# A change to a kernel

A Trainium2 kernel in raw Bass. Each change is traced through the code before it is run; then its result is given, and at the end why.

## The inputs

From the reference program:

~~~python
D_MODEL = 1024
BATCH = 1
SEQ = 512
DEPTH = 2
N_MIXERS = 2
N_CONV = (DEPTH + 1) // 2
N_ATTN = DEPTH // 2
CONV_WIDTH = 31
N_HEADS = 8
HEAD_DIM = D_MODEL // (2 * N_HEADS)
V_DIM = 2 * HEAD_DIM
Q_BLOCK = 128
NUM_BUCKETS = 32
MAX_EXACT = NUM_BUCKETS // 2
MAX_DISTANCE = 128
D_FF = int(math.ceil(8 * D_MODEL / 3 / 256) * 256)
PLE_DIM = 256
EPS = 1e-6
CHUNK = 64
A_HEADS = 8
A_HEAD_DIM = 64
A_WIDTH = A_HEADS * A_HEAD_DIM
IDX_HEADS = 8
IDX_DIM = 64
TOPK_MAX = 256
B_WIDTH = 512
B_GROUPS = 8
SHORT_CONV = 3
C_WIDTH = 512
POOL_WINDOWS = (2, 4, 8, 16)
C_GROUPS = len(POOL_WINDOWS)
C_GROUP_DIM = C_WIDTH // C_GROUPS
D_HEADS = 8
D_NOPE = 64
D_ROPE = 32
D_V = 64
Q_LORA = 384
KV_LORA = 256
ROPE_BASE = 10000.0
D_FF_2 = 2816
FFN_CONV = 3
LN_EPS = 1e-5
RMS_EPS = 1e-6
DN_ALPHA = (2 * DEPTH) ** 0.25
DN_BETA = (8 * DEPTH) ** -0.25
NEG = -1e30
EVEN_IN = sum(EVEN_SIZES)
EVEN_OUT = A_WIDTH + B_WIDTH
ODD_SIZES = (C_WIDTH, Q_LORA, KV_LORA, D_ROPE)
N_ODD = DEPTH // 2
def setup_inputs(seed=0):
    out = dict(first_inputs(seed))
    for name, value in second_inputs(seed + 1).items():
        if name != "x":
            out[name + "_2"] = value
    return out
def setup_inputs(seed=0):
    import zlib
    import numpy as np
    out = dict(_drawn_inputs(seed))
    spreads = {}
    factors = {'attn_lambda_k2': 2.992,
     'ple_norm_g': 3.713,
     'ada_b_2': 3.18,
     'ln_mix_g_2': 3.728,
     'ln_mix_b_2': 3.979,
     'ln_ffn_g_2': 3.982,
     'ln_ffn_b_2': 4.013,
     'q_norm_g_2': 8.0,
     'w_uq_2': 4.317,
     'kv_norm_g_2': 8.0}
    for name, (base, spread) in spreads.items():
        noise = np.random.default_rng([zlib.crc32(name.encode()), seed]).standard_normal(out[name].shape)
        drawn = base * np.exp(spread * noise) if base else spread * noise
        out[name] = __import__('jax').numpy.asarray(drawn.astype(out[name].dtype))
    for name, factor in factors.items():
        out[name] = (out[name] * factor).astype(out[name].dtype)
    return out
~~~

## The kernel

This version passes the check below. Parts that the changes do not touch are left out, as marked.

~~~python
import math
from contextlib import ExitStack
import concourse.bass as bass
import numpy as np
from concourse import mybir
F32 = mybir.dt.float32
F32R = mybir.dt.float32r
ALU = mybir.AluOpType
ACT = mybir.ActivationFunctionType
AX = mybir.AxisListType
P = 128
S = 512
D = 1024
DC = D // P
# ... lines 15 to 17 left out
HC = FC // 2
# ... lines 19 to 31 left out
QK_DIM = NOPE + ROPE
# ... lines 33 to 69 left out
    def stage(name, slots, tiles_of_slot, transfers=1):
# ... lines 71 to 81 left out
        for part in "ab":
# ... lines 83 to 118 left out
class Step:
    def __init__(self, first, counter=None, unroll=0):
        self.first, self.counter, self.unroll = first, counter, unroll
    def at(self, f):
        if self.counter is None:
            return f(self.first)
        return f(self.first) + self.counter * (f(self.first + self.unroll) - f(self.first))
def run_steps(engine, n, body, unroll=4, peel=0, tail=0):
    for j in range(min(peel, n)):
        body(Step(j))
    turns = (n - peel - tail) // unroll
# ... lines 130 to 133 left out
    else:
        turns = 0
# ... lines 136 to 143 left out
    def take(self, sem, n):
        return self.next(sem, n) - n
class Chain:
# ... lines 147 to 150 left out
    def begin(self, per):
        self.base += self.local
        self.local, self.per = 0, per
# ... lines 154 to 161 left out
    def __call__(self, instruction, open_=0):
# ... lines 163 to 165 left out
def build(nc, a, out):
    stages, landed_due, tiles_after, split_no, slot_width, hi_free = plan_slots()
    n_slots = len(slot_width)
    with ExitStack() as ctx:
# ... lines 170 to 182 left out
        u_hi, u_lo = sb("u_hi", DC * S, F32R), sb("u_lo", DC * S, F32R)
# ... lines 184 to 190 left out
        mod = sb("mod", 96)
        small = sb("small", 64)
        ada_rows = sb("ada_rows", 6 * D // TURN)
        norm_gain, norm_shift = sb("norm_gain", 3 * DC), sb("norm_shift", 3 * DC)
        ps = ctx.enter_context(nc.psum_tensor("ps", [P, 8, S], F32))
        bias_rows = nc.dram_tensor("bias_rows", [HEADS, 640], F32).ap()
        def chunk(t, c, n=1):
            return t[:, c * S:(c + n) * S]
# ... lines 199 to 201 left out
        def pcol(name, i=0):
            at = PARAM_AT[name] + i
            return par[:, at:at + 1]
# ... lines 205 to 263 left out
        def tap_diag(c, t):
            at = pe_base[c] + t
            src, at = (diag_early, at) if c < 5 else (diag_late, at - early_taps)
# ... lines 267 to 274 left out
        def even_k(g):
            return [rinv[0], rinv[1], sum1, sum2][g // 2] if g % 2 else chunk(act, E_K + g // 2)
# ... lines 277 to 283 stand in the diff
        pool_in = [act[:, 16 * S + g * POOLW:16 * S + (g + 1) * POOLW] for g in range(4)]
        lat = [arena[:, 3072 + i * S:3072 + (i + 1) * S] for i in range(5)]
# ... lines 286 to 302 left out
        tile_done = sem("tile_done")
# ... lines 304 to 308 left out
        half_chain = sem("half_chain")
# ... lines 310 to 325 left out
        rinv_done = sem("rinv_done")
        t_ready = sem("t_ready")
        hi_done = sem("hi_done")
        x_ready = sem("x_ready")
# ... lines 330 to 340 left out
        xn_ready = sem("xn_ready")
# ... lines 342 to 350 left out
        d_chain, a_chain = sem("d_chain"), sem("a_chain")
# ... lines 352 to 391 left out
        def _(sp):
# ... lines 393 to 398 left out
            def load(name, sources, unroll=4, only=None):
                k0, slots, _ = stages[name]
                def body(st):
                    s = (k0 + st.first) % RING
                    if k0 + st.first >= RING:
                        sp.wait_ge(tile_done, st.at(lambda j: tiles_after[k0 + j - RING]))
                    for dst, src in sources(st, raw[s]):
                        sp.dma_start(dst, src).then_inc(landed[s], 16)
# ... lines 407 to 493 left out
            sp.wait_ge(tile_done, stages["e_out"][2] + 1)
# ... lines 495 to 507 left out
        def _(pe):
# ... lines 509 to 511 left out
            def slot_of(name, st):
                k0 = stages[name][0]
                k = k0 + st.first
                pe.wait_ge(w_ready, st.at(lambda j: split_no[k0 + j]))
                return w_hi(k), w_lo[k % RING]
# ... lines 517 to 520 left out
            def open_tile(t0, st, per, i):
                t = lambda j: t0 + per * j + i
                pe.wait_ge(tile_used, st.at(lambda j: t(j) + 1))
                return ps[:, t(st.first) % BANKS]
            def product(bank, w, x, start, stop):
                pe.matmul(bank, w[0], x[0], start=start, stop=False)
                pe.matmul(bank, w[0], x[1], start=False, stop=False)
                return pe.matmul(bank, w[1], x[0], start=False, stop=stop)
            def halves(pair_, f):
                return f(pair_[0]), f(pair_[1])
            def xu(k):
                return chunk(u_hi, k), chunk(u_lo, k)
            def plain_cols(w, i, k):
                return halves(w, lambda t: t[:, k * 256 + i * P:k * 256 + (i + 1) * P])
# ... lines 535 to 541 stand in the diff
                def drained():
                    w = slot_of(name, Step(last))
                    banks = [open_tile(t0, Step(last), 2, i) for i in range(2)]
                    for k in range(DC):
                        for i in range(2):
                            if kc[i] == DC:
                                mm = product(banks[i], cols(w, i, k), x[i](k), k == 0, k == DC - 1)
                                if k == DC - 1:
                                    mm.then_inc(tile_done, 1)
                        if k < DC - 1:
                            mm.then_inc(x_free, 1)
                    if kc[1] < DC:
                        for k in range(kc[1]):
                            mm = product(banks[1], cols(w, 1, k), x[1](k), k == 0, k == kc[1] - 1)
                        mm.then_inc(tile_done, 1)
                def body(st):
                    w = slot_of(name, st)
                    for i in range(2):
                        bank = open_tile(t0, st, 2, i)
                        for k in range(kc[i]):
                            mm = product(bank, cols(w, i, k), x[i](k), k == 0, k == kc[i] - 1)
                        mm.then_inc(tile_done, 1)
                    if behind:
                        behind(st.first)
                if not wait:
                    run_steps(pe, stages[name][1], body, 4)
                    return
                for k in order:
                    if stat and k == order[-2]:
                        stat()
                    if k == order[-1] and kc[1] < DC:
                        for q in range(kc[1]):
                            product(banks[1], cols(w, 1, q), x[1](q), q == 0, q == kc[1] - 1)
                    pe.wait_ge(x_ready, n.next(x_ready))
                    if k == order[0]:
                        w = slot_of(name, Step(0))
                        banks = [open_tile(t0, Step(0), 2, i) for i in range(2)]
                    for i in range(2):
                        if kc[i] == DC:
# ... lines 581 to 600 stand in the diff
                x0 = n.take(x_ready, HC)
                def body(st):
                    w = slot_of(name, st)
                    bank = open_tile(t0, st, 1, 0)
                    for k in range(HC):
                        if k in (0, HC - 1):
                            pe.wait_ge(x_ready, x0 + (HC - 1 if k == 0 else HC))
                        mm = product(bank, halves(w, lambda t: t[:, k * P:(k + 1) * P]),
                                     (chunk(act_hi, k), chunk(act_lo, k)), k == 0, k == HC - 1)
                    mm.then_inc(tile_done, 1)
# ... lines 611 to 639 left out
            def values(name):
                t0 = stages[name][2]
                def body(st):
                    w = slot_of(name, st)
                    for i in range(2):
                        bank = open_tile(t0, st, 2, i)
                        for b in range(2):
                            for k in range(DC):
                                mm = product(bank[:, b * 256:(b + 1) * 256],
                                             halves(xu(k), lambda t: t[:, tok(2 * i + b)]),
                                             halves(w, lambda t: t[:, k * 256:(k + 1) * 256]), k == 0, k == DC - 1)
                        mm.then_inc(tile_done, 1)
# ... lines 652 to 713 left out
            def qkv_attention():
                G = HEADS
                first = stages["qk0"][2]
                x0 = n.take(x_ready, DC)
# ... lines 718 to 789 left out
                def stat(g):
# ... lines 791 to 842 left out
                for i in range(2):
# ... lines 844 to 846 left out
                    mm.then_inc(tile_done, 1)
                w = slot_of("wo", Step(3))
                banks = [open_tile(first_wo, Step(3), 2, i) for i in range(2)]
                for k in range(DC):
                    for i in range(2):
                        mm = product(banks[i], plain_cols(w, i, k), xu(k), k == 0, k == DC - 1)
                        if k == DC - 1:
                            mm.then_inc(tile_done, 1)
# ... lines 855 to 872 left out
                mm.then_inc(pe_taps_done, 1)
            stage_gemm("pw1", behind=lambda c: pe_taps(c - 1) if c else None)
# ... lines 875 to 881 stand in the diff
                    stage_down(f"down{i}{part}")
                pe.wait_ge(p_ready, i + 1)
                stage_gemm(f"ple{i}", (xu, lambda k: (chunk(p_hi, k), chunk(p_lo, k))), kc=(DC, 2), stat=rms_stat, drain=True)
# ... lines 885 to 895 left out
            mm.then_inc(tile_done, 1)
# ... lines 897 to 899 left out
            mm.then_inc(tile_done, 1)
# ... lines 901 to 914 left out
            stage_gemm("e_qk", wait=False)
            def gate_slot(j):
                t0 = stages["e_gate"][2]
                w = slot_of("e_gate", Step(j))
                for i in range(2):
# ... lines 920 to 922 left out
                    mm.then_inc(tile_done, 1)
            values("e_v")
            stage_gemm("e_conv", wait=False)
# ... lines 926 to 930 left out
            def gate_behind_scores():
                gate_slot(1)
                pe.wait_ge(tile_used, stages["e_out"][2] + BANKS)
            attention("dsa", gate_behind_scores)
# ... lines 935 to 941 stand in the diff
                for i in chunks:
                    pe.wait_ge(squared, n.next(squared))
                    pe.matmul(ps[:, 4 if i < 3 else 5], ones, sq[i % 2], start=i in (0, 3), stop=i in (2, 4)).then_inc(stat_done, 1)
            def behind_input(j):
                if j in (1, 2):
                    lat_stats((2 * j - 2, 2 * j - 1))
                if j == 3:
# ... lines 949 to 955 stand in the diff
                w = raw_slot("o_uq", j)
                for i in range(2):
                    bank = open_tile(t0, Step(j), 2, i)
                    for k in range(3):
                        mm = pe.matmul(bank, w[:, k * 256 + i * P:k * 256 + (i + 1) * P], lat[k], start=k == 0, stop=k == 2)
                    mm.then_inc(tile_done, 1)
# ... lines 962 to 965 left out
            for hd in range(HEADS):
# ... lines 967 to 969 left out
                mm.then_inc(tile_done, 1)
            for b in range(NB):
# ... lines 972 to 974 left out
                mm.then_inc(tile_done, 1)
            def pool_products():
# ... lines 977 to 979 left out
                for g in range(4):
                    bank = open_tile(t0, Step(0), 4, g)
                    pe.matmul(bank, w[:, g * P:(g + 1) * P], pool_in[g][:, 16:], start=True, stop=True).then_inc(tile_done, 1)
                pe.wait_ge(tile_used, stages["o_out"][2] + BANKS)
            pe.wait_ge(odd_ready, 1)
            attention("mla", pool_products)
# ... lines 986 to 992 stand in the diff
        def _(dve):
            n = Tally()
# ... lines 995 to 997 left out
            def read_tile(st, f):
                dve.wait_ge(tile_done, st.at(lambda j: f(j) + 1))
# ... lines 1000 to 1005 left out
            def sums_add(c, base):
# ... lines 1007 to 1011 left out
                else:
                    dve.tensor_tensor(sum2 if c == DC - 1 else square_sum_bank, square_sum_bank, sq[c % 2], ALU.add).then_inc(summed, 1)
            def low(t, hi, lo, count):
                dve.wait_ge(hi_done, count)
                dve.tensor_tensor(lo, t, hi.bitcast(F32), ALU.subtract).then_inc(x_ready, 1)
            def low_u(c, count, t=None):
                low(sq[c % 2] if t is None else t, chunk(u_hi, c), chunk(u_lo, c), count)
            def rms_apply(gain, gain_at):
                full = [ps[:, 6], ps[:, 7]]
                i0, x0 = n.take(hi_done, DC), n.take(x_ready, DC)
                n.take(t_ready, DC)
                dve.wait_ge(rinv_done, n.next(rinv_done))
                for c in range(DC + 1):
                    if c < DC:
                        if c >= 2:
                            dve.wait_ge(x_ready, x0 + c - 1)
                        dve.scalar_tensor_tensor(full[c % 2], chunk(h, c), pcol(gain, gain_at + c), ps[:, 5],
# ... lines 1029 to 1039 stand in the diff
                dve.wait_ge(mean_done, n.next(mean_done))
                dve.wait_ge(var_stat, n.next(var_stat))
                link(dve.scalar_tensor_tensor(var, var, 1.0 / D, rinv[1], ALU.mult, ALU.subtract))
                link(dve.tensor_scalar(var, var, 0.0, None, ALU.max))
                dve.sem_inc(var_done, 1)
                dve.wait_ge(mean_copied, n.next(mean_copied))
                for c in range(DC // 2):
                    link(dve.scalar_tensor_tensor(chunk(src, c), ps[:, 4], -1.0 / D, chunk(src, c), ALU.mult, ALU.add))
                dve.wait_ge(rinv_done, n.next(rinv_done))
                for c in range(DC):
# ... lines 1050 to 1056 stand in the diff
            def mixer_gains():
                for i, (name, at, sh) in enumerate((("ln_mix", 0, 24), ("ln_ffn", 0, 48), ("ln_mix", DC, 72))):
                    cut_ = slice(i * DC, (i + 1) * DC)
                    col = lambda s: par[:, PARAM_AT[f"{name}_{s}"] + at:PARAM_AT[f"{name}_{s}"] + at + DC]
                    scale_cols, shift_cols = mod[:, sh + 8:sh + 16], mod[:, sh:sh + 8]
                    link(dve.tensor_tensor(norm_gain[:, cut_], col("g"), scale_cols, ALU.mult))
                    link(dve.tensor_tensor(norm_shift[:, cut_], col("b"), scale_cols, ALU.mult))
                    link(dve.tensor_tensor(norm_shift[:, cut_], norm_shift[:, cut_], shift_cols, ALU.add))
                dve.sem_inc(gains_ready, 1)
            def residual(name, bias=None, gate=None, first=True, sums=True, scaled=False, gain=None, between=None):
# ... lines 1067 to 1076 left out
                def body(st):
# ... lines 1078 to 1081 left out
                    if ln:
                        g = mod[:, gate + st.first:gate + st.first + 1] if st.counter is None else \
                            mod[:, bass.ds(st.at(lambda j: gate + j), 1)]
                        if first:
                            t = act_tmp[st.first % 2]
                            link(dve.tensor_scalar(t, bank, g, None, ALU.mult))
                            dve.scalar_tensor_tensor(hc, hc, DN_ALPHA, t, ALU.mult, ALU.add).then_inc(tile_used, 1)
                        else:
                            dve.scalar_tensor_tensor(hc, bank, g, hc, ALU.mult, ALU.add).then_inc(tile_used, 1)
# ... lines 1091 to 1118 left out
                if gain:
                    i0, _ = n.take(hi_done, DC), n.take(x_ready, DC)
                    def operand_low(c):
                        dve.wait_ge(hi_done, i0 + c + 1)
                        dve.scalar_tensor_tensor(chunk(u_lo, c), chunk(h, c), pcol(gain[0], gain[1] + c), chunk(u_hi, c).bitcast(F32),
                                                 ALU.mult, ALU.subtract).then_inc(x_ready, 1)
# ... lines 1125 to 1172 left out
            def up_stage(i, part):
                t0 = stages[f"up{i}{part}"][2]
                a0, y0, i0, x0 = [n.take(s_, HC) for s_ in (act_done, t_ready, hi_done, x_ready)]
# ... lines 1176 to 1179 left out
                def body(st):
                    ada_link.step(st)
                    bank = read_tile(st, lambda j: t0 + 2 * j)
                    dve.tensor_tensor(act_tmp[st.first % 2], bank, rinv[0], ALU.mult).then_inc(gate_scaled, 1)
                    ada_step(i, st, jj)
                    bank = read_tile(st, lambda j: t0 + 2 * j + 1)
                    dve.wait_ge(act_done, st.at(lambda j: a0 + j + 1))
                    t = sq[st.first % 2]
                    dve.wait_ge(x_ready, st.at(lambda j: x0 + j))
                    dve.tensor_tensor(t, act_tmp[st.first % 2], bank, ALU.mult).then_inc(t_ready, 1)
                    dve.wait_ge(t_ready, st.at(lambda j: y0 + j + 1))
                    dve.sem_inc(tile_used, 2)
                    low(t, chunk_at(act_hi, st, lambda j: j), chunk_at(act_lo, st, lambda j: j), st.at(lambda j: i0 + j + 1))
# ... lines 1193 to 1198 left out
            def up_conv_stage(i, layer, part):
                t0 = stages[f"up{i}{part}"][2]
                a0, i0, x0 = n.take(act_done, 3 * HC), n.take(hi_done, HC), n.take(x_ready, HC)
                n.take(t_ready, HC)
                z = 0 if part == "a" else HC
                def body(st):
                    link.step(st)
                    par_ = st.first % 2
                    tiles = [(act_tmp[par_], z), (rinv[par_], FC + z)]
                    banks = [read_tile(st, lambda j: t0 + 2 * j), read_tile(st, lambda j: t0 + 2 * j + 1)]
                    dve.wait_ge(act_done, st.at(lambda j: a0 + 3 * j + 2))
                    for back in (1, 2):
                        for (y, at), bank in zip(tiles, banks):
                            spare = 0 if back == 2 and y is tiles[1][0] else 1
                            tap = pcol_at("ffn_conv_w", st, lambda j: layer * 132 + (at + j) * 3 + 2 - back)
                            link(dve.scalar_tensor_tensor(y[:, back:], bank[:, 0:S - back], tap, y[:, back:], ALU.mult, ALU.add), spare)
                    dve.sem_inc(h_ready, 1)
                    dve.sem_inc(tile_used, 2)
                    dve.wait_ge(act_done, st.at(lambda j: a0 + 3 * j + 3))
                    dve.wait_ge(x_ready, st.at(lambda j: x0 + j))
                    dve.tensor_tensor(sq[par_], act_tmp[par_], rinv[par_], ALU.mult).then_inc(t_ready, 1)
                    low(sq[par_], chunk_at(act_hi, st, lambda j: j), chunk_at(act_lo, st, lambda j: j), st.at(lambda j: i0 + j + 1))
# ... lines 1221 to 1223 left out
            def ple_stage(i, sums):
# ... lines 1225 to 1229 left out
                i0, x0 = n.take(hi_done, DC), n.take(x_ready, DC)
                link.begin(1)
                def scale(j):
                    link.step(Step(j))
                    dve.tensor_tensor(act_tmp[j % 2], one_tile(t0 + 2 * j), rinv[0], ALU.mult).then_inc(gate_scaled, 1)
                def add(j):
                    bank = one_tile(t0 + 2 * j + 1)
                    dve.wait_ge(act_done, a0 + j + 1)
                    link(dve.tensor_tensor(bank, act_tmp[j % 2], bank, ALU.mult))
# ... lines 1239 to 1251 stand in the diff
                    add(j)
                    if sums and j:
                        sums_add(j - 1, base)
                if sums:
# ... lines 1256 to 1372 left out
            def attention(kind, beside=None):
# ... lines 1374 to 1378 left out
                i0, x0 = [n.take(s_, G if norm else G // 2) for s_ in (hi_done, x_ready)]
# ... lines 1380 to 1617 left out
                link(dve.tensor_tensor(y, one_tile(stages["e_gate"][2] + t), y, ALU.mult))
# ... lines 1619 to 1624 left out
            def gated_low(g, first=i0):
                if g == 0:
                    gated(2)
                    gated(3)
                if g in (2, 3):
                    for t in (2 * g - 4, 2 * g - 3):
# ... lines 1631 to 1641 stand in the diff
            for i in range(5):
                link(dve.tensor_copy(lat[i], one_tile(t0 + i)))
                dve.sem_inc(tile_used, 1)
# ... lines 1645 to 1652 left out
                link(dve.tensor_copy(pool_in[g][:, 16:], one_tile(stages["o_in"][2] + 6 + g)))
                dve.sem_inc(tile_used, 1)
            def pool_means(g):
                win = WINDOWS[g]
                src, k = pool_in[g], 1
                while k < win:
# ... lines 1659 to 1661 left out
                    src, k = dst, 2 * k
# ... lines 1663 to 1704 left out
            def pooled(g):
                if g == 0:
                    t0 = stages["o_pool"][2]
                    for i in range(4):
                        dve.tensor_scalar(pool_in[i][:, 16:], one_tile(t0 + i), pcol("pool_scale", i), None, ALU.mult).then_inc(t_ready, 1)
                    dve.wait_ge(t_ready, n.seen["t_ready"])
                    dve.sem_inc(tile_used, 4)
                if g in (2, 3):
                    for i in (2 * g - 4, 2 * g - 3):
# ... lines 1714 to 1720 stand in the diff
            ln_apply(h, last=True)
        @block.gpsimd
        def _(pool):
            inverses = [0]
            def low_halves(name, first, last):
                k0 = stages[name][0]
                def body(st):
                    j = first + st.first
                    at = lambda x: k0 + first + x
                    r, width = (k0 + j) % RING, slot_width[k0 + j]
                    pool.wait_ge(w_rounded, st.at(lambda x: split_no[at(x)]))
                    pool.tensor_tensor(w_lo[r][:, 0:width], raw[r][:, 0:width], w_hi(k0 + j)[:, 0:width].bitcast(F32),
                                       ALU.subtract).then_inc(w_ready, 1)
                run_steps(pool, last - first, body, 4)
            means = [0]
            def centre(src):
                means[0] += 1
                pool.wait_ge(mean_copied, means[0])
                for c in range(DC // 2, DC):
                    pool.tensor_tensor(chunk(src, c), chunk(src, c), sum1, ALU.add).then_inc(centred, 1)
# ... lines 1741 to 1747 left out
            def side_sums(c):
                acc = side_acc[c % 2]
                for i in range(1, SIDE_TAPS[c]):
# ... lines 1751 to 1754 left out
                    pool.tensor_tensor(acc, acc, side_prod[m % 3], ALU.add).then_inc(side_added, 1)
# ... lines 1756 to 1778 left out
            for name, (_, slots, _) in stages.items():
# ... lines 1780 to 1783 left out
                if name == "wo":
                    after = (QKV_UNITS + ("wo", "wo"))[2:]
                    for i in range(HEADS + 1):
# ... lines 1787 to 1792 left out
                        if nexts[-1] == "wo":
                            if i == HEADS:
                                pool.wait_ge(mixed, 4 * HEADS)
                            low_halves("wo", i - HEADS + 1, i - HEADS + 2)
                        else:
# ... lines 1798 to 1806 stand in the diff
                    low_halves(name, 1, slots)
                else:
                    low_halves(name, 0, slots)
            centre(h)
        @block.scalar
        def _(sc):
            n = Tally()
            link = Chain(sc, a_chain)
            def tile_ready(st, f):
                sc.wait_ge(tile_done, st.at(lambda j: f(j) + 1))
                return ps[:, f(st.first) % BANKS]
            def squares(wait, src, ln, loop=True):
                s0 = n.take(summed, DC - 1 if ln else 9)
                def body(st):
                    wait(st)
                    if loop or st.first >= 2:
                        sc.wait_ge(summed, st.at(lambda j: s0 + (j - 1 if ln else j)))
                    sc.activation(sq[st.first % 2], chunk_at(src, st, lambda j: j), ACT.Square).then_inc(squared, 1)
# ... lines 1825 to 1829 left out
            def split(k):
# ... lines 1831 to 1834 left out
                if slot >= HI_RING:
                    sc.wait_ge(tile_done, st.at(lambda j: hi_free[f(j)]))
                sc.wait_ge(landed[slot % RING], st.at(lambda j: landed_due[f(j)]))
                width = slot_width[slot]
                sc.activation(w_hi(slot)[:, 0:width], raw[slot % RING][:, 0:width], ACT.Copy).then_inc(w_rounded, 1)
            def split_after(name, st):
                k0 = stages[name][0]
                split((st, lambda j: k0 + j + HI_RING))
# ... lines 1843 to 1846 left out
            def left_chunk(c):
                sc.wait_ge(x_free, n.seen.get(x_free.name, 0) + c + 1)
            def residual(name, ln, per=2, gain=None):
                ln_table_ahead()
                t0 = stages[name][2]
                def wait(st):
# ... lines 1853 to 1857 left out
                else:
                    s0 = n.take(summed, 9)
                    n.take(x_ready, DC)
                    def operand_high(c):
                        sc.activation(chunk(u_hi, c), chunk(h, c), ACT.Copy, scale=pcol(gain[0], gain[1] + c)).then_inc(hi_done, 1)
# ... lines 1863 to 1887 left out
            def splits(name):
                for j in range(stages[name][1]):
                    split_after(name, Step(j))
            def inverse_root(src, scale, eps, to, done=rinv_done, mark=None, root=None):
# ... lines 1892 to 1894 left out
                sc.activation(to if root is None else root, to, ACT.Exp, scale=-0.5).then_inc(done, 1)
# ... lines 1896 to 1903 left out
            def ln(eps, src, func, gain, shift, then=None, last=False, beside=None):
                link.begin(0)
                sc.wait_ge(stat_done, n.next(stat_done))
                sc.activation(rinv[1], ps[:, 4], ACT.Square, scale=1.0 / D).then_inc(mean_done, 1)
                sc.activation(sum1, ps[:, 4], ACT.Copy, scale=-1.0 / D).then_inc(mean_copied, 1)
# ... lines 1909 to 1911 left out
                link(sc.activation(sum2, ps[:, 5], ACT.Ln, bias=eps))
                sc.activation(ps[:, 6], sum2, ACT.Exp, scale=-0.5).then_inc(rinv_done, 1)
                x0 = n.take(x_ready, 0 if last else DC)
                for c in range(DC):
                    sc.wait_ge(xn_ready, n.next(xn_ready))
# ... lines 1917 to 1922 stand in the diff
                        sc.wait_ge(x_ready, x0 + c)
                    sc.activation(ps[:, 7], x, func, bias=shift(c), scale=gain(c)).then_inc(hi_done, 1)
                if then:
                    for c in range(DC):
                        then(c)
            def operand(c, src, func, bias, scale=1.0):
# ... lines 1929 to 1932 left out
                sc.activation(chunk(u_hi, c), src, func, bias=bias, scale=scale).then_inc(hi_done, 1)
            def to_mixer(c, sh, scl):
                operand(c, chunk(h, c), ACT.Identity, mod[:, sh + c:sh + c + 1], mod[:, scl + c:scl + c + 1])
            def mixer_ln(i, name, at, beside):
                column = lambda t: lambda c: t[:, i * DC + c:i * DC + c + 1]
                def new_h(c):
                    sc.activation(chunk(h, c), chunk(h, c), ACT.Identity, bias=pcol(f"{name}_b", at + c), scale=pcol(f"{name}_g", at + c)).then_inc(h_new, 1)
# ... lines 1940 to 1942 left out
            def gates(name, func, which, biased=False):
                t0 = stages[name][2]
                def body(st):
                    bank = tile_ready(st, lambda j: t0 + 2 * j + which)
                    sc.wait_ge(tile_used, st.at(lambda j: BANKS + t0 + 2 * j - 2))
                    bias = pcol_at("conv_b_pw1", st, lambda j: DC + j) if biased else con[:, CONST_AT["zero"]:CONST_AT["zero"] + 1]
                    sc.activation(act_tmp[st.first % 2], bank, func, bias=bias).then_inc(act_done, 1)
                return body
            def scaled_gates(func, count):
                a0 = n.take(gate_scaled, count)
                def body(st):
                    sc.wait_ge(gate_scaled, st.at(lambda j: a0 + j + 1))
                    t = act_tmp[st.first % 2]
                    sc.activation(t, t, func).then_inc(act_done, 1)
                return body
            def ada_load(layer, st, jj):
                first = jj(st.first)
                s_ = first % 4
                for kk in range(2):
# ... lines 1962 to 1964 left out
                    cols = slice(at, at + D) if st.counter is None else bass.ds(at, D)
                    rows = a["ada_w"][layer][(2 * s_ + kk) * P:(2 * s_ + kk + 1) * P]
                    sc.dma_start(ada_slot[kk], rows[:, cols]).then_inc(ada_landed[kk], 16)
            def swiglu(i, part):
# ... lines 1969 to 1971 left out
                gate = scaled_gates(ACT.Silu, HC)
                jj = (lambda j: j + 1) if part == "a" else (lambda j: j + HC + 3)
                def body(st):
                    gate(st)
                    split_after(name, st)
                    sc.wait_ge(t_ready, st.at(lambda j: y0 + j + 1))
                    high(chunk_at(act_hi, st, lambda j: j), sq[st.first % 2])
                    if part == "a" or st.first < HC - 1:
                        ada_load(i, st, jj)
                run_steps(sc, HC, body, 4, tail=2)
            def conv_taps(i, layer, part):
# ... lines 1983 to 1989 left out
                def body(st):
                    for k, (y, at) in enumerate([(act_tmp[st.first % 2], z), (rinv[st.first % 2], FC + z)]):
                        bank = tile_ready(st, lambda j: t0 + 2 * j + k)
                        tap = pcol_at("ffn_conv_w", st, lambda j: layer * 132 + (at + j) * 3 + 2)
                        sc.activation(y, bank, ACT.Copy, scale=tap).then_inc(act_done, 1)
                    split_after(name, st)
                    sc.wait_ge(h_ready, st.at(lambda j: h0 + j + 1))
                    y = rinv[st.first % 2]
                    sc.activation(y, y, ACT.Silu).then_inc(act_done, 1)
                    sc.wait_ge(t_ready, st.at(lambda j: y0 + j + 1))
                    high(chunk_at(act_hi, st, lambda j: j), sq[st.first % 2])
# ... lines 2001 to 2047 left out
            def qkv_attention():
# ... lines 2049 to 2052 left out
                x0 = n.take(x_ready, G)
# ... lines 2054 to 2154 left out
            for c in range(DC):
# ... lines 2156 to 2162 left out
                for i in range(SIDE_TAPS[c]):
# ... lines 2164 to 2166 left out
                    if i == 0:
                        if c >= 2:
                            sc.wait_ge(side_used, c - 1)
                        sc.activation(side_acc[c % 2], x, ACT.Identity, bias=pcol("conv_dw_b", c), scale=tap).then_inc(side_ready, 1)
# ... lines 2171 to 2173 left out
                    sc.activation(side_prod[m % 3], x, ACT.Copy, scale=tap).then_inc(side_ready, 1)
# ... lines 2175 to 2179 left out
            for i in range(2):
# ... lines 2181 to 2183 left out
                sc.activation(p_hi[:], p_sb[:, 0:2 * S], ACT.Copy).then_inc(p_rounded, 1)
                for j in range(DC):
                    split_after(f"down{i}a", Step(j))
                    if j in (3, 7):
                        ada_load(i, Step(HC + 1 + j // 4), lambda j: j)
                swiglu(i, "b")
# ... lines 2190 to 2210 stand in the diff
                    gate(Step(DC - 1))
                    operand_half(DC - 2)
                    split_after("ple1", Step(DC - 1))
                    sc.wait_ge(tile_used, BANKS + t0 + 2 * DC)
                    operand_half(DC - 1)
                    break
                s0 = n.take(summed, 9)
                def square(c):
# ... lines 2219 to 2227 stand in the diff
                    if c >= 1:
# ... lines 2229 to 2243 stand in the diff
                inverse_root(ps[:, 4], 1.0 / D, eps_rms, qkv_root, done=token_root)
                qkv_attention()
                residual("wo", False, gain=("ffn_norm_g", DC))
            splits("e_index")
            splits("e_keyw")
# ... lines 2249 to 2253 left out
            for t in range(8):
                bank, to = tile_ready(Step(0), lambda _: stages["e_qk"][2] + t), even_q if t < 4 else even_k
                for r in range(2):
                    rows = slice(64 * r, 64 * r + 64)
                    sc.activation(to(2 * (t % 4) + r)[rows], bank[rows], ACT.Copy, scale=64 ** -0.5 if t < 4 else 1.0).then_inc(tile_used if r else even_copied, 1)
# ... lines 2259 to 2263 left out
            for t in range(4):
                bank = tile_ready(Step(0), lambda _: stages["e_v"][2] + t)
                sc.activation(vv[:, 2 * (t % 2):2 * (t % 2) + 2, t // 2 * 256:(t // 2 + 1) * 256],
                              bank.rearrange("p (b n) -> p b n", b=2), ACT.Copy).then_inc(tile_used, 1)
                sc.wait_ge(tile_used, BANKS + stages["e_v"][2] + t + 1)
                sc.sem_inc(even_copied, 1)
                if t % 2:
                    split_after("e_v", Step(t // 2))
            sc.wait_ge(relu_used, 3 * HEADS)
            t0 = stages["e_conv"][2]
            for j in range(4):
                bank = tile_ready(Step(0), lambda _: t0 + 2 * j)
# ... lines 2276 to 2285 stand in the diff
                        sc.wait_ge(t_ready, first + t + 1)
                        high(chunk(u_hi, 4 + t), chunk(act, E_CV + t))
            attention("dsa", gated_high)
            mixer_ln(0, "ln_mix", 0, residual("e_out", True))
            conv_taps(2, 0, "a")
            splits("down2a")
# ... lines 2292 to 2314 left out
            for hd in range(HEADS):
                sc.activation(act[NOPE:P, (8 + hd) * S:(9 + hd) * S], ps[NOPE:P, 6], ACT.Copy).then_inc(key_copied, 1)
            split(stages["o_out"][0])
            split(stages["o_out"][0] + 1)
            y0, x0 = n.take(t_ready, 4), n.take(x_ready, 4)
# ... lines 2320 to 2331 left out
def constant_arrays():
# ... lines 2333 to 2342 left out
    cols = [ident, ident[::-1], np.ones((P, P), np.float32), ones64, key_fold, chunkmask, ahead,
# ... lines 2344 to 2350 left out
    scale = np.float32(QK_DIM ** -0.5)
# ... lines 2352 to 2428 left out
~~~

## The check

Each version is built for the chip and then run in the instruction-level simulator with its race detector on. The run must end, and the outputs must be finite and agree with the reference within bounds. A version can fail by a data race, a semaphore race, a deadlock, NaN or inf, wrong values, a read of memory that it has not written, or a refusal by the build. The simulator fills memory that was never written with NaN and refuses most reads of bytes that still belong to an earlier tile. The race detector takes semaphore waits and drains, with what follows from them, as order. Queue order serves between TensorE's matmuls and transposes, except in the row-tile case below; on another engine it does not order a compute instruction's write after an earlier compute instruction's read, whatever the distance. It also counts as data races, when nothing orders them, two engines on one PSUM bank and 32-partition quadrant, reads included; two matmuls from different row tiles of one tiling mode into one bank and quadrant; and two Pool instructions in which different Q7 cores both read or both write the same 16 partitions, the cores being counted from each operand's start partition. A wait on an engine's compute instruction covers its earlier compute instructions. Most reads of SBUF or PSUM bytes last written under another tensor's name are refused, padding included.

## Change 1, to the kernel above

~~~diff
--- before.py
+++ after.py
@@ -277,7 +277,7 @@
         def distance_rows(g):
             return slice(0, 64) if g % 2 else slice(64, P)
         square_sum_bank = ps[:, 5]
-        full_bank = [ps[:, 5], ps[:, 7]]
+        full_bank = [ps[:, 4], ps[:, 7]]
         index_w = small[:, 0:32]
         index_raw = rinv[0]
         POOLW = 16 + S
@@ -535,7 +535,7 @@
             def pair_cols(w, i, k):
                 return halves(w, lambda t: t[:, i * DC * P + k * P:i * DC * P + (k + 1) * P])
             PLAIN = ("pw2", "wo", "e_index", "e_qk", "e_gate", "e_out", "o_in", "o_out")
-            def stage_gemm(name, x=(xu, xu), kc=(DC, DC), wait=True, behind=None, order=range(DC), stat=None, drain=False):
+            def stage_gemm(name, x=(xu, xu), kc=(DC, DC), wait=True, behind=None, order=range(DC), stat=None, drain=False, fill=0):
                 t0 = stages[name][2]
                 cols = plain_cols if name in PLAIN else pair_cols
                 last = stages[name][1] - 1
@@ -581,20 +581,36 @@
                             mm = product(banks[i], cols(w, i, k), x[i](k), k == order[0], k == order[-1])
                             if k == order[-1]:
                                 mm.then_inc(tile_done, 1 if kc[1] == DC else 2)
+                    if fill and order.index(k) in (3, 5):
+                        if k == order[3]:
+                            w_next = slot_of(name, Step(1))
+                            second = [open_tile(t0, Step(1), 2, i) for i in range(2)]
+                        q = order[order.index(k) // 2 - 1]
+                        for i in range(2):
+                            product(second[i], cols(w_next, i, q), x[i](q), q == 0, False)
                 if behind:
                     behind(0)
-                rest(name, body, last - 1 if drain else last)
+                if fill:
+                    w = slot_of(name, Step(1))
+                    for i in range(2):
+                        for k in range(fill, DC):
+                            mm = product(second[i], cols(w, i, k), x[i](k), False, k == DC - 1)
+                        mm.then_inc(tile_done, 1)
+                    if behind:
+                        behind(1)
+                first = 2 if fill else 1
+                rest(name, body, (last if drain else last + 1) - first, first)
                 if drain:
                     drained()
-            def rest(name, body, count):
+            def rest(name, body, count, first=1):
                 turns = count // 4
                 if turns > 1:
                     with pe.Fori(0, turns) as i:
                         for s in range(4):
-                            body(Step(1 + s, i, 4))
+                            body(Step(first + s, i, 4))
                 else:
                     turns = 0
-                for j in range(1 + 4 * turns, 1 + count):
+                for j in range(first + 4 * turns, first + count):
                     body(Step(j))
             def stage_down(name):
                 t0 = stages[name][2]
@@ -875,7 +891,7 @@
             pe_taps(DC - 1)
             pe.wait_ge(pe_taps_used, DC - 1)
             ln_stat(chunk(conv_out, DC - 1), lambda: pe.wait_ge(h_ready, DC), [chunk(conv_out, c) for c in range(DC - 1)])
-            stage_gemm("pw2", drain=True)
+            stage_gemm("pw2", drain=True, fill=2)
             for i in range(2):
                 for part in "ab":
                     stage_gemm(f"up{i}{part}", wait=part == "a", stat=rms_stat if part == "a" else None)
@@ -935,7 +951,7 @@
             stage_gemm("e_out", order=(4, 5, 6, 7, 0, 1, 2, 3))
             residual_stat("e_out")
             for part in "ab":
-                stage_gemm(f"up2{part}", wait=part == "a")
+                stage_gemm(f"up2{part}", wait=part == "a", fill=2)
                 stage_down(f"down2{part}")
             residual_stat("down2b")
             def lat_stats(chunks):
@@ -949,7 +965,7 @@
                     lat_stats((4,))
                     pe.wait_ge(key_turned, 1)
                     pe.matmul(ps[:, 6], key_fold, key_parts, start=True, stop=True).then_inc(key_folded, 1)
-            stage_gemm("o_in", behind=behind_input)
+            stage_gemm("o_in", behind=behind_input, fill=2)
             t0 = stages["o_uq"][2]
             pe.wait_ge(lat_ready, 3)
             for j in range(4):
@@ -986,7 +1002,7 @@
             stage_gemm("o_out")
             residual_stat("o_out")
             for part in "ab":
-                stage_gemm(f"up3{part}", wait=part == "a")
+                stage_gemm(f"up3{part}", wait=part == "a", fill=2)
                 stage_down(f"down3{part}")
             residual_stat("down3b")
         @block.vector
@@ -1029,11 +1045,12 @@
                                                  ALU.mult, ALU.mult).then_inc(t_ready, 1)
                     if c >= 1:
                         low_u(c - 1, i0 + c, full[(c - 1) % 2])
-            def ln_apply(src, last=False):
+            def ln_apply(src, last=False, mixer=None):
                 var, root, full = ps[:, 5], ps[:, 6], ps[:, 7]
                 i0 = n.take(hi_done, 0 if last else DC)
                 n.take(x_ready, 0 if last else DC)
                 c0 = n.take(centred, DC // 2)
+                n0 = n.take(xn_ready, DC)
                 def operand_low(c):
                     dve.wait_ge(hi_done, i0 + c + 1)
                     dve.tensor_tensor(chunk(u_lo, c), full, chunk(u_hi, c).bitcast(F32), ALU.subtract).then_inc(x_ready, 1)
@@ -1050,7 +1067,12 @@
                     if c >= DC // 2:
                         dve.wait_ge(centred, c0 + c - DC // 2 + 1)
                     dve.tensor_tensor(chunk(src, c), chunk(src, c), root, ALU.mult).then_inc(xn_ready, 1)
-                    if c and not last:
+                    if c == 0 and mixer is not None:
+                        at = mixer * DC
+                        dve.wait_ge(xn_ready, n0 + 1)
+                        link(dve.tensor_scalar(full, chunk(src, 0), norm_gain[:, at:at + 1], norm_shift[:, at:at + 1], ALU.mult, ALU.add))
+                        operand_low(0)
+                    if c > (0 if mixer is None else 1) and not last:
                         operand_low(c - 1)
                 if not last:
                     operand_low(DC - 1)
@@ -1239,13 +1261,9 @@
                     dve.tensor_tensor(chunk(h, j), bank, chunk(h, j), ALU.add).then_inc(tile_used, 2)
                 def operand_low(c):
                     dve.wait_ge(hi_done, i0 + c + 1)
-                    if sums:
-                        dve.scalar_tensor_tensor(chunk(u_lo, c), chunk(h, c), pcol("attn_norm_g", c), chunk(u_hi, c).bitcast(F32),
-                                                 ALU.mult, ALU.subtract).then_inc(x_ready, 1)
-                        return
                     if c % 2:
                         dve.tensor_copy(chunk(u_hi, c), full_bank[1]).then_inc(half_chain, 1)
-                        dve.wait_ge(half_chain, (c + 1) // 2)
+                        dve.wait_ge(half_chain, DC // 2 * i + (c + 1) // 2)
                     dve.tensor_tensor(chunk(u_lo, c), full_bank[c % 2], chunk(u_hi, c).bitcast(F32), ALU.subtract).then_inc(x_ready, 1)
                 for j in range(DC - 1):
                     scale(j)
@@ -1631,11 +1649,11 @@
                         low_u(4 + t, first + t + 1, chunk(act, E_CV + t))
             attention("dsa", gated_low)
             residual("e_out", gate=16)
-            ln_apply(h)
+            ln_apply(h, mixer=0)
             for part in "ab":
                 up_conv_stage(2, 0, part)
                 residual(f"down2{part}", gate=40, first=part == "a", sums=part == "b")
-            ln_apply(h)
+            ln_apply(h, mixer=1)
             link.begin(0)
             n.take(squared, 5)
             t0 = stages["o_in"][2]
@@ -1714,7 +1732,7 @@
                         low_u(i, i0 + i + 1, pool_in[i][:, 16:])
             attention("mla", pooled)
             residual("o_out", gate=48 + 16)
-            ln_apply(h)
+            ln_apply(h, mixer=2)
             for part in "ab":
                 up_conv_stage(3, 1, part)
                 residual(f"down3{part}", gate=48 + 40, first=part == "a", sums=part == "b")
@@ -1798,9 +1816,10 @@
                             low_halves(nexts[-1], 0, 1)
                     low_halves(name, 2, slots)
                 elif name in ("e_out", "o_out"):
-                    low_halves(name, 0, 2)
+                    first = 1 if name == "e_out" else 2
+                    low_halves(name, 0, first)
                     normalise({"e_out": "dsa", "o_out": "mla"}[name])
-                    low_halves(name, 2, slots)
+                    low_halves(name, first, slots)
                 elif name in ("up2a", "o_in", "up3a"):
                     low_halves(name, 0, 1)
                     centre(h)
@@ -1917,6 +1936,9 @@
                     x = chunk(src, c)
                     if last:
                         sc.activation(x, x, func, bias=shift(c), scale=gain(c)).then_inc(h_out, 1)
+                        continue
+                    if c == 0 and then:
+                        sc.activation(chunk(u_hi, c), x, func, bias=shift(c), scale=gain(c)).then_inc(hi_done, 1)
                         continue
                     link(sc.activation(chunk(u_hi, c), x, func, bias=shift(c), scale=gain(c)))
                     if c:
@@ -2190,21 +2212,22 @@
                 residual(f"down{i}b", False, 1, gain=("ple_norm_g", i * DC))
                 gate = scaled_gates(ACT.Sigmoid, DC)
                 t0 = stages[f"ple{i}"][2]
+                x0 = n.take(x_ready, DC)
+                def operand_half(c):
+                    src = chunk(h, c)
+                    scale, shift, func = (mod[:, 8 + c:9 + c], mod[:, c:c + 1], ACT.Identity) if i else (pcol("attn_norm_g", c), 0.0, ACT.Copy)
+                    if c < DC - 1:
+                        left_chunk(c)
+                    if c % 2 == 0:
+                        link(sc.activation(chunk(u_hi, c), src, func, bias=shift, scale=scale))
+                    if c >= 2:
+                        sc.wait_ge(x_ready, x0 + c - 1)
+                    sc.activation(full_bank[c % 2], src, func, bias=shift, scale=scale).then_inc(hi_done, 1)
+                link.begin(0)
                 if i == 1:
-                    x0 = n.take(x_ready, DC)
                     for j in range(DC - 1):
                         gate(Step(j))
                         split_after("ple1", Step(j))
-                    def operand_half(c):
-                        src, scale, shift = chunk(h, c), mod[:, 8 + c:9 + c], mod[:, c:c + 1]
-                        if c < DC - 1:
-                            left_chunk(c)
-                        if c % 2 == 0:
-                            link(sc.activation(chunk(u_hi, c), src, ACT.Identity, bias=shift, scale=scale))
-                        if c >= 2:
-                            sc.wait_ge(x_ready, x0 + c - 1)
-                        sc.activation(full_bank[c % 2], src, ACT.Identity, bias=shift, scale=scale).then_inc(hi_done, 1)
-                    link.begin(0)
                     sc.wait_ge(mod_ready, 1)
                     for c in range(DC - 2):
                         operand_half(c)
@@ -2219,9 +2242,6 @@
                     sc.wait_ge(tile_used, BANKS + t0 + 2 * c + 2)
                     sc.wait_ge(summed, s0 + c)
                     sc.activation(sq[c % 2], chunk(h, c), ACT.Square).then_inc(squared, 1)
-                def operand_high(c):
-                    sc.activation(chunk(u_hi, c), chunk(h, c), ACT.Copy, scale=pcol("attn_norm_g", c)).then_inc(hi_done, 1)
-                n.take(x_ready, DC)
                 for c in range(DC - 1):
                     gate(Step(c))
                     split_after("ple0", Step(c))
@@ -2229,15 +2249,13 @@
                         square(c - 1)
                 square(DC - 2)
                 for c in range(DC - 2):
-                    left_chunk(c)
-                    operand_high(c)
+                    operand_half(c)
+                gate(Step(DC - 1))
+                operand_half(DC - 2)
                 split_after("ple0", Step(DC - 1))
-                gate(Step(DC - 1))
-                left_chunk(DC - 2)
-                operand_high(DC - 2)
+                square(DC - 1)
+                operand_half(DC - 1)
                 n.next(x_free, DC - 1)
-                square(DC - 1)
-                operand_high(DC - 1)
                 ln_table_ahead()
                 link.begin(0)
                 sc.wait_ge(stat_done, n.next(stat_done))
@@ -2276,10 +2294,12 @@
                 sc.wait_ge(tile_used, BANKS + t0 + 2 * j - 2)
                 sc.activation(act_tmp[j % 2], bank, ACT.Copy).then_inc(act_done, 1)
                 split_after("e_conv", Step(j))
-            splits("e_gate")
+            split_after("e_gate", Step(0))
             n.take(x_ready, 4)
             y0 = n.take(t_ready, 4)
             def gated_high(g, first=y0):
+                if g == 0:
+                    split_after("e_gate", Step(1))
                 if g in (1, 2):
                     sc.wait_ge(tile_done, stages["e_out"][2])
                     for t in (2 * g - 2, 2 * g - 1):
~~~

### Trace

1. The hunks in order.
- `full_bank` moves from PSUM banks 5/7 to 4/7.
- `stage_gemm` gains `fill`; `rest` gains `first`.
- pw2, up2a/b, o_in and up3a/b pass `fill=2`.
- `ln_apply` gains `mixer`, an `xn_ready` tally and a DVE write of bank 7.
- `ple_stage`'s `operand_low` loses the `sums` branch; the `half_chain` target gains `DC // 2 * i`.
- Pool takes one `e_out` low half before `normalise`, not two.
- The scalar `ln` takes chunk 0 straight to `u_hi`.
- Scalar `operand_half` now serves ple0 too, and the ple0 order changes.
- One `e_gate` split moves into `gated_high(0)`.

2. Fill arithmetic, natural order. At index 3, `w_next` is slot 1 and the tiles are t0+2 and t0+3; q = 3//2-1 = 0, so `start` is true. At index 5, q = 1 and `start` is false. Chunks 0 and 1 were waited for already. After slot 0, k runs 2..7 with `start` false, and `stop` comes at 7. All eight chunks enter once. Could a start in slot 1 clear the bits of slot 0? The Trainium skill's PSUM page says `first_mm` clears one bank in the written quadrants. The four consecutive tiles fall in four banks if BANKS is at least 4. Banks 5 to 7 serve as `var`, `root` and `full`, and bank 4 holds the sum for the mean, which suggests BANKS is 4; its line is left out. With 4 or 8 the banks differ. This closes.

3. Fill counts. up2a has HC = 11 slots, so `last` is 10, the count is 11-2 = 9, and there are 2 turns: slots 2..9, then a loop over range(10, 11) gives slot 10. pw2 has `last` 3 and drain: count 1, body(2), then drained slot 3. o_in calls `behind(0)`, `behind(1)`, then 2 onward once each. `tile_done` goes up twice for slot 1, after slot 0's two. up2b and up3b pass `wait=False` and return before the fill. No count is lost.

4. Can slot 1 be opened that early? `open_tile` wants `tile_used` at t+1, meaning the tile BANKS back is consumed. For up2a, o_in and up3a the earlier stage's tiles are all used before its residual is normalised. The w_ready wait needs Pool: it does slot 0, `centre(h)`, then slot 1. `centre` waits for `mean_copied`, which is issued before any operand. Scalar splits run ahead by HI_RING slots, and `then` work comes only after all chunks. Pool's pw2 lines are left out; nothing printed makes them depend on pw2's products. No cycle appears.

5. Mixer chunk 0. DVE increments `xn_ready`, waits for n0+1, and writes bank 7 through `link`. Scalar writes `u_hi` 0 with `hi_done` i0+1. `operand_low(0)` waits for that and reads bank 7. At c = 1 scalar writes `u_hi` 1, waits for `x_ready` x0+1, then overwrites bank 7. So bank 7 passes DVE to scalar through `x_ready`. DVE skips the usual low at c = 1 and resumes with low(1) at c = 2. Eight lows result.

6. The operands of that new DVE instruction: SBUF source, two fp32 [P,1] scalars, fp32 PSUM output. `norm_gain` and `norm_shift` come from DVE's linked `mixer_gains`. Columns 0, 8 and 16 match its three passes. Does a non-mixer `ln` reach the scalar shortcut? It is keyed on `then`; `mixer_ln` defines `new_h` for that use. The pw2 call is left out, so its pairing with `mixer=None` is unseen. `new_h` follows the operand loop, whose last `x_ready` wait covers DVE's read of chunk 0.

7. ple0 operands. Scalar fills bank 4 (even c) or 7 (odd c). Even c writes `u_hi` linked; odd c leaves that to DVE's copy. `half_chain` targets are 1..4 for i = 0 and 5..8 for i = 1, matching four copies per stage. At c >= 2 scalar waits for x0+c-1, that is low(c-2), the last reader of the same bank. Chunks 0..6 keep `left_chunk`; chunk 7 follows `square(7)`, which waits for all tiles used.

8. Is h ready at each c? `square(6)` waits for `tile_used` through chunk 6, before operands 0..5. `gate(7)` and `operand_half(6)` follow; `operand_half(7)` follows `square(7)`. Good. Copy with bias 0.0 and a pointer scale is the same affine as before, and bank 4 and 7 writes are fp32.

9. Why bank 4? In ple0 `square_sum_bank` is 5 and is live, so 5 would clash. Bank 4 held ple's own rms statistic, presumably consumed into `rinv[0]` before the gates start. The later statistic, read by `inverse_root(ps[:, 4], ...)`, is written by PE after `summed`. Could PE write bank 4 while DVE reads it in low(6)? Scalar issues `operand_half(6)`, then `square(7)`, so the final sum needs scalar's bank 4 write to be complete. DVE's order of low(6) and the final `sums_add` is left out. If low(6) precedes the add, `summed` covers the read; the scalar order suggests that. This remains the main risk.

10. Could ple0 now deadlock? `operand_half(5)` waits for low(3), and `gate(7)` comes behind it. DVE must do low(3) before add(7). The ple1 path already has this scalar order against the same DVE function; the DVE tail is left out. The split after `gate(7)` waits only on PE tiles. `x_free`'s tally moves after its last use. ple1's bank 4 reads end before the last `x_ready`, which e_index awaits.

11. e_out. Scalar now splits one slot ahead before attention, the other in `gated_high(0)`. Pool takes one low, normalises, then takes the rest, so it no longer waits on the late split. PE's e_out slot 1 comes after all operand chunks. The two moves agree.

12. Forecast: no printed line gives a fault. The riskiest new access is DVE's low(6) read of bank 4 before PE's statistic, closed by `summed` if DVE reads first. Next is the shared DVE tail. A race is the likeliest failure if either guess is off, but a pass is the likelier outcome.

Verdict before the run: it passes the check (chance of passing: 72 in 100).

### Result

The version passed the check. It also gave the right result on a Trainium2 chip.

## Why change 1 passed

A near version failed with a data race:

~~~text
RaceCondition: Single-core race (core 0)
READ(h_59) without proper synchronization with prior op WRITE(h_59) which is DVE instruction #1288, but this READ is only synchronized with DVE instructions through #1287.
Prior Instruction I-13587 : DVE TensorTensor wait:S[rinv_done]>=15 out=[dt.float32@h_59_set:[[4096, 128], [1, 512]]] in=[dt.float32@h_59_set:[[4096, 128], [1, 512]], dt.float32@ps_set+3072:[[4096, 128], [1, 512]]] op=AluOpType.mult  update:S[xn_ready]++1
[cut]
~~~

From that version to this one:

~~~diff
--- before.py
+++ after.py
@@ -1051,4 +1051,5 @@
                 n.take(x_ready, 0 if last else DC)
                 c0 = n.take(centred, DC // 2)
+                n0 = n.take(xn_ready, DC)
                 def operand_low(c):
                     dve.wait_ge(hi_done, i0 + c + 1)
@@ -1069,5 +1070,5 @@
                     if c == 0 and mixer is not None:
                         at = mixer * DC
-                        dve.wait_ge(xn_ready, n.take(xn_ready, DC) + 1)
+                        dve.wait_ge(xn_ready, n0 + 1)
                         link(dve.tensor_scalar(full, chunk(src, 0), norm_gain[:, at:at + 1], norm_shift[:, at:at + 1], ALU.mult, ALU.add))
                         operand_low(0)
~~~

The easiest break is the DVE's new read of `chunk(src, 0)` just after its own in-place `dve.tensor_tensor(chunk(src, c), chunk(src, c), root, ALU.mult).then_inc(xn_ready, 1)`. The Trainium skill's VectorE page says that the drain that follows every DVE op does not make a same-engine read after write safe, so a semaphore wait or an explicit drain must cover it; here it is a wait.

That wait needs a target no earlier increment can meet. Every `ln_apply` call raises `xn_ready` DC = 8 times, whether or not `mixer` is set. Here `n0 = n.take(xn_ready, DC)` stands at the head and counts every call, so `n0 + 1` is this call's first product.

The near version called `n.take` inside `if c == 0 and mixer is not None`. A call with `mixer=None` then left the tally behind. Such a call must precede a mixer call, though its line is left out, since otherwise both versions would wait for the same values. If exactly one precedes mixer 0, the target there was 1 where 9 was due, already met.

The message fits: the prior op is the TensorTensor `mult` on `h_59` with `update:S[xn_ready]++1`, and a later read is ordered only through #1287, one short of #1288. The reader is cut off, so `tensor_scalar` is likely. The rule comes from the skill page and the message, the counts from the code.

The trace in hindsight. The forecast was right. Step 5 names the deciding wait, "increments `xn_ready`, waits for n0+1", but never counts n0 across calls without `mixer`, which is the whole difference from the near version.

Step 10 is false in "waits only on PE tiles": `split` also has `sc.wait_ge(landed[slot % RING], ...)`, a wait on the weight load.

Step 2 guesses BANKS. Steps 4, 6, 9 and 10 lean on left-out lines: Pool's pw2 part, the pw2 `ln` call, and the DVE's order in the ple tail. The pass settles, for the simulator, the bank 4 read against PE's statistic and the feared ple0 deadlock; the right result on the chip is reported separately.

To carry over. When a new wait uses a running tally of a semaphore that a shared helper raises on every call, check that the tally advances on every call too, not just in the branch that waits.
